# Overlap around the layer norms: first-tile transposes issued inside the last accumulation, and half of a weight remainder moved from the vector engine to GpSimd

A Trainium2 kernel in raw Bass, reviewed for correctness before it was run.

## The reference

~~~python
import math
import jax, jax.numpy as jnp
from jax import lax
import numpy as np
D_MODEL = 1024
BATCH = 1
SEQ = 256
DEPTH = 2
D_CONV = 256
CONV_WIDTH = 3
D_SSM = 256
SSM_GROUP = 16
N_SSM_GROUPS = D_SSM // SSM_GROUP
SSM_STATE = 64
DT_MIN = 1e-3
DT_MAX = 1e-1
N_Q_HEADS = 8
N_KV_HEADS = 2
HEAD_DIM = 64
D_ATTN = N_Q_HEADS * HEAD_DIM
D_KV = N_KV_HEADS * HEAD_DIM
WINDOW = 128
BLOCK = 128
N_BRANCH = 3
D_FF = 2816
ALPHA = (2 * DEPTH) ** 0.25
BETA = (8 * DEPTH) ** -0.25
LN_EPS = 1e-5
D_IN = 3 * D_CONV + D_SSM + D_ATTN + 2 * D_KV + N_BRANCH * D_MODEL
kernel_name = 'hybrid_gated_conv_s5_swa_macaron_deepnorm'
def layer_norm(x, g, b):
    xf = x.astype(jnp.float32)
    mu = jnp.mean(xf, axis=-1, keepdims=True)
    var = jnp.mean(jnp.square(xf - mu), axis=-1, keepdims=True)
    y = (xf - mu) * lax.rsqrt(var + LN_EPS)
    return (y * g.astype(jnp.float32) + b.astype(jnp.float32)).astype(x.dtype)
def swiglu(x, w_gate, w_up, w_down):
    return (jax.nn.silu(x @ w_gate) * (x @ w_up)) @ w_down
def short_conv_mixer(b_gate, c_gate, h, conv_w, conv_b):
    z = c_gate * h
    kern = conv_w[:, None, :].astype(z.dtype)
    y = lax.conv_general_dilated(z, kern, window_strides=(1,), padding=[(CONV_WIDTH - 1, 0)],
                                 dimension_numbers=('NWC', 'WIO', 'NWC'), feature_group_count=D_CONV)
    return b_gate * (y + conv_b)
def s5_mixer(u, a_re, a_im, log_dt, b_re, b_im, c_re, c_im, d_skip, w_glu):
    f32 = jnp.float32
    bsz, s, _ = u.shape
    uf = u.astype(f32).reshape(bsz, s, N_SSM_GROUPS, SSM_GROUP)
    lr = a_re.astype(f32)
    li = a_im.astype(f32)
    dt = jnp.exp(log_dt.astype(f32))[:, None]
    mag = jnp.exp(lr * dt)
    ang = li * dt
    abar_re = mag * jnp.cos(ang)
    abar_im = mag * jnp.sin(ang)
    nr = abar_re - 1.0
    ni = abar_im
    den = lr * lr + li * li
    coef_re = (nr * lr + ni * li) / den
    coef_im = (ni * lr - nr * li) / den
    br = b_re.astype(f32)
    bi = b_im.astype(f32)
    bbar_re = coef_re[..., None] * br - coef_im[..., None] * bi
    bbar_im = coef_re[..., None] * bi + coef_im[..., None] * br
    bu_re = jnp.einsum('bsgc,gpc->bsgp', uf, bbar_re)
    bu_im = jnp.einsum('bsgc,gpc->bsgp', uf, bbar_im)
    aa_re = jnp.broadcast_to(abar_re, bu_re.shape)
    aa_im = jnp.broadcast_to(abar_im, bu_im.shape)
    def combine(e1, e2):
        a1r, a1i, b1r, b1i = e1
        a2r, a2i, b2r, b2i = e2
        return (a2r * a1r - a2i * a1i,
                a2r * a1i + a2i * a1r,
                a2r * b1r - a2i * b1i + b2r,
                a2r * b1i + a2i * b1r + b2i)
    _, _, xs_re, xs_im = lax.associative_scan(combine, (aa_re, aa_im, bu_re, bu_im), axis=1)
    y = (jnp.einsum('bsgp,gcp->bsgc', xs_re, c_re.astype(f32))
         - jnp.einsum('bsgp,gcp->bsgc', xs_im, c_im.astype(f32)))
    y = y + d_skip.astype(f32).reshape(N_SSM_GROUPS, SSM_GROUP) * uf
    y = jax.nn.gelu(y.reshape(bsz, s, D_SSM))
    y = y * jax.nn.sigmoid(y @ w_glu.astype(f32))
    return y.astype(u.dtype)
def sliding_window_attention(q, k, v, sinks):
    f32 = jnp.float32
    bsz, s, _ = q.shape
    nb = s // BLOCK
    grp = N_Q_HEADS // N_KV_HEADS
    qb = q.astype(f32).reshape(bsz, nb, BLOCK, N_KV_HEADS, grp, HEAD_DIM) * (HEAD_DIM ** -0.5)
    kb = k.astype(f32).reshape(bsz, nb, BLOCK, N_KV_HEADS, HEAD_DIM)
    vb = v.astype(f32).reshape(bsz, nb, BLOCK, N_KV_HEADS, HEAD_DIM)
    pad = ((0, 0), (1, 0), (0, 0), (0, 0), (0, 0))
    kk = jnp.concatenate([jnp.pad(kb, pad)[:, :-1], kb], axis=2)
    vv = jnp.concatenate([jnp.pad(vb, pad)[:, :-1], vb], axis=2)
    scores = jnp.einsum('bnqhgd,bnkhd->bnhgqk', qb, kk)
    qpos = jnp.arange(BLOCK)[:, None] + BLOCK
    kpos = jnp.arange(2 * BLOCK)[None, :]
    diff = qpos - kpos
    band = (diff >= 0) & (diff < WINDOW)
    has_prev = (jnp.arange(nb) > 0)[:, None, None] | (kpos >= BLOCK)[None]
    mask = band[None] & has_prev
    scores = jnp.where(mask[None, :, None, None], scores, -jnp.inf)
    sink = sinks.astype(f32).reshape(N_KV_HEADS, grp)[None, None, :, :, None, None]
    m = jnp.maximum(jnp.max(scores, axis=-1, keepdims=True), sink)
    p = jnp.exp(scores - m)
    probs = p / (jnp.sum(p, axis=-1, keepdims=True) + jnp.exp(sink - m))
    out = jnp.einsum('bnhgqk,bnkhd->bnqhgd', probs, vv)
    return out.reshape(bsz, s, D_ATTN).astype(q.dtype)
def hybrid_mixer(x, w_in, conv_w, conv_b, ssm_a_re, ssm_a_im, ssm_log_dt, ssm_b_re, ssm_b_im,
                 ssm_c_re, ssm_c_im, ssm_d, ssm_w_glu, attn_sinks, w_br_conv, w_br_ssm, w_br_attn, w_out):
    bsz, s, _ = x.shape
    proj = x @ w_in
    widths = [D_CONV, D_CONV, D_CONV, D_SSM, D_ATTN, D_KV, D_KV]
    offs = [int(o) for o in np.cumsum(widths)]
    b_g, c_g, h, u, q, k, v, gates = jnp.split(proj, offs, axis=-1)
    y_conv = short_conv_mixer(b_g, c_g, h, conv_w, conv_b) @ w_br_conv
    y_ssm = s5_mixer(u, ssm_a_re, ssm_a_im, ssm_log_dt, ssm_b_re, ssm_b_im,
                     ssm_c_re, ssm_c_im, ssm_d, ssm_w_glu) @ w_br_ssm
    y_attn = sliding_window_attention(q, k, v, attn_sinks) @ w_br_attn
    g = jax.nn.sigmoid(gates).reshape(bsz, s, N_BRANCH, D_MODEL)
    merged = g[:, :, 0] * y_conv + g[:, :, 1] * y_ssm + g[:, :, 2] * y_attn
    return merged @ w_out
def setup_inputs(seed: int = 0) -> dict:
    key = jax.random.key(seed)
    ks = jax.random.split(key, 32)
    L = DEPTH
    def nrm(k, shape, scale):
        return jax.random.normal(k, shape, jnp.float32) * scale
    def gain(k):
        return 1.0 + nrm(k, (L, D_MODEL), 0.01)
    n_idx = jnp.arange(SSM_STATE, dtype=jnp.float32)
    return {
        'x': nrm(ks[0], (BATCH, SEQ, D_MODEL), 1.0),
        'ffn1_w_gate': nrm(ks[1], (L, D_MODEL, D_FF), D_MODEL ** -0.5),
        'ffn1_w_up': nrm(ks[2], (L, D_MODEL, D_FF), D_MODEL ** -0.5),
        'ffn1_w_down': nrm(ks[3], (L, D_FF, D_MODEL), BETA * D_FF ** -0.5),
        'ln1_g': gain(ks[4]),
        'ln1_b': nrm(ks[5], (L, D_MODEL), 0.01),
        'w_in': nrm(ks[6], (L, D_MODEL, D_IN), D_MODEL ** -0.5),
        'conv_w': nrm(ks[7], (L, CONV_WIDTH, D_CONV), CONV_WIDTH ** -0.5),
        'conv_b': nrm(ks[8], (L, D_CONV), 0.01),
        'ssm_a_re': -0.5 + nrm(ks[9], (L, N_SSM_GROUPS, SSM_STATE), 0.01),
        'ssm_a_im': jnp.pi * n_idx + nrm(ks[10], (L, N_SSM_GROUPS, SSM_STATE), 0.01),
        'ssm_log_dt': jax.random.uniform(ks[11], (L, N_SSM_GROUPS), jnp.float32,
                                         math.log(DT_MIN), math.log(DT_MAX)),
        'ssm_b_re': nrm(ks[12], (L, N_SSM_GROUPS, SSM_STATE, SSM_GROUP), (2 * SSM_GROUP) ** -0.5),
        'ssm_b_im': nrm(ks[13], (L, N_SSM_GROUPS, SSM_STATE, SSM_GROUP), (2 * SSM_GROUP) ** -0.5),
        'ssm_c_re': nrm(ks[14], (L, N_SSM_GROUPS, SSM_GROUP, SSM_STATE), SSM_STATE ** -0.5),
        'ssm_c_im': nrm(ks[15], (L, N_SSM_GROUPS, SSM_GROUP, SSM_STATE), SSM_STATE ** -0.5),
        'ssm_d': nrm(ks[16], (L, D_SSM), 1.0),
        'ssm_w_glu': nrm(ks[17], (L, D_SSM, D_SSM), D_SSM ** -0.5),
        'attn_sinks': nrm(ks[18], (L, N_Q_HEADS), 0.5),
        'w_br_conv': nrm(ks[19], (L, D_CONV, D_MODEL), D_CONV ** -0.5),
        'w_br_ssm': nrm(ks[20], (L, D_SSM, D_MODEL), D_SSM ** -0.5),
        'w_br_attn': nrm(ks[21], (L, D_ATTN, D_MODEL), D_ATTN ** -0.5),
        'w_out': nrm(ks[22], (L, D_MODEL, D_MODEL), BETA * D_MODEL ** -0.5),
        'ln2_g': gain(ks[23]),
        'ln2_b': nrm(ks[24], (L, D_MODEL), 0.01),
        'ffn2_w_gate': nrm(ks[25], (L, D_MODEL, D_FF), D_MODEL ** -0.5),
        'ffn2_w_up': nrm(ks[26], (L, D_MODEL, D_FF), D_MODEL ** -0.5),
        'ffn2_w_down': nrm(ks[27], (L, D_FF, D_MODEL), BETA * D_FF ** -0.5),
        'ln3_g': gain(ks[28]),
        'ln3_b': nrm(ks[29], (L, D_MODEL), 0.01),
    }
def reference(x, ffn1_w_gate, ffn1_w_up, ffn1_w_down, ln1_g, ln1_b, w_in, conv_w, conv_b,
              ssm_a_re, ssm_a_im, ssm_log_dt, ssm_b_re, ssm_b_im, ssm_c_re, ssm_c_im, ssm_d,
              ssm_w_glu, attn_sinks, w_br_conv, w_br_ssm, w_br_attn, w_out, ln2_g, ln2_b,
              ffn2_w_gate, ffn2_w_up, ffn2_w_down, ln3_g, ln3_b):
    for l in range(DEPTH):
        x = layer_norm(ALPHA * x + 0.5 * swiglu(x, ffn1_w_gate[l], ffn1_w_up[l], ffn1_w_down[l]),
                       ln1_g[l], ln1_b[l])
        mix = hybrid_mixer(x, w_in[l], conv_w[l], conv_b[l], ssm_a_re[l], ssm_a_im[l], ssm_log_dt[l],
                           ssm_b_re[l], ssm_b_im[l], ssm_c_re[l], ssm_c_im[l], ssm_d[l], ssm_w_glu[l],
                           attn_sinks[l], w_br_conv[l], w_br_ssm[l], w_br_attn[l], w_out[l])
        x = layer_norm(ALPHA * x + mix, ln2_g[l], ln2_b[l])
        x = layer_norm(ALPHA * x + 0.5 * swiglu(x, ffn2_w_gate[l], ffn2_w_up[l], ffn2_w_down[l]),
                       ln3_g[l], ln3_b[l])
    return x
_drawn_inputs = setup_inputs
def setup_inputs(seed=0):
    import zlib
    import numpy as np
    out = dict(_drawn_inputs(seed))
    spreads = {}
    factors = {'ln1_g': 3.669,
     'ln1_b': 3.439,
     'conv_b': 29.411,
     'ssm_a_re': 64.0,
     'ssm_a_im': 60.688,
     'ssm_log_dt': 62.656,
     'ssm_b_re': 64.0,
     'ssm_b_im': 64.0,
     'ssm_c_re': 64.0,
     'ssm_c_im': 64.0,
     'attn_sinks': 61.76,
     'ln2_g': 3.932,
     'ln2_b': 3.821,
     'ln3_g': 3.776,
     'ln3_b': 3.771}
    for name, (base, spread) in spreads.items():
        noise = np.random.default_rng([zlib.crc32(name.encode()), seed]).standard_normal(out[name].shape)
        drawn = base * np.exp(spread * noise) if base else spread * noise
        out[name] = __import__('jax').numpy.asarray(drawn.astype(out[name].dtype))
    for name, factor in factors.items():
        out[name] = (out[name] * factor).astype(out[name].dtype)
    return out
~~~

## The kernel before

This version passed the check below.

Parts that the change does not touch are left out, as marked.

~~~python
import math
from contextlib import ExitStack
import concourse.bass as bass
from concourse import mybir
F32 = mybir.dt.float32
F32R = mybir.dt.float32r
BF16 = mybir.dt.bfloat16
ALU = mybir.AluOpType
ACT = mybir.ActivationFunctionType
AX = mybir.AxisListType
P = 128
DEPTH, D, SEQ, DFF = 2, 1024, 256, 2816
KC = D // P
NT = SEQ // P
ALPHA = (2 * DEPTH) ** 0.25
EPS = 1e-5
UPPER_FIRST = (4, 5, 6, 7, 0, 1, 2, 3)
PAIRS = ((4, 5), (6, 7), (0, 1), (2, 3))
SLOTS = 3
CHUNK = 2048
STEPS = DFF // 256
FFN_CHUNKS = 3 * STEPS
PROJ_CHUNKS = 19
MIX_CHUNKS = PROJ_CHUNKS + 8
LAYER_CHUNKS = 2 * FFN_CHUNKS + MIX_CHUNKS
# ... lines 26 to 28 left out
GATE_PAIRS = 5
ATTN, CONV_SSM = (19, 21), (20, 22)
OUT = (23, 24, 25, 26)
K0 = (0, MIX0, FFN0[1])
OFF_B, OFF_C, OFF_H, OFF_U, OFF_Q, OFF_K, OFF_G = 0, 256, 512, 768, 1024, 1536, 1792
HD, HEADS = 64, 8
STATE_TILES = 8
MASKED = -3.0e38
TWO_PI_A = 6.28125
TWO_PI_B = 1.934051513671875e-3
TWO_PI = 2 * math.pi
TWO_PI_C = TWO_PI - TWO_PI_A - TWO_PI_B
ROUND = 1.5 * 2.0 ** 23
DMAS = [1] * LAYER_CHUNKS
# ... lines 43 to 49 left out
LANDED = [16 * sum(DMAS[_j] for _j in range(_k % SLOTS, _k + 1, SLOTS)) for _k in range(LAYER_CHUNKS)]
LANDED_LAYER = [16 * sum(DMAS[_s::SLOTS]) for _s in range(SLOTS)]
N_LN = 96
ROW_ARE, ROW_AIM, ROW_DT, ROW_CW, ROW_CB, ROW_D, N_SMALL = 0, 16, 32, 48, 60, 64, 68
# ... lines 54 to 64 left out
def trunk(nc, x, ffn1_w_gate, ffn1_w_up, ffn1_w_down, ln1_g, ln1_b, w_in, conv_w, conv_b,
# ... lines 66 to 69 left out
    with ctx:
        def sb(name, shape, dt=F32):
            return ctx.enter_context(nc.sbuf_tensor(name, shape, dt))
        def overlay(first, second):
            size = [sum(4 * math.prod(shape[1:]) for _, shape, _ in s) for s in (first, second)]
            held, brief = (second, first) if size[1] >= size[0] else (first, second)
            with ExitStack() as own:
                over = [own.enter_context(nc.sbuf_tensor(*a)) for a in brief]
# ... lines 78 to 141 left out
        ps = ctx.enter_context(nc.psum_tensor("ps", [P, 8, 512], F32))
        hid_dram = nc.dram_tensor("hid_dram", (4, 32, 4, P), F32, kind="Internal").ap()
        acc = ps[:, 0:4, :].rearrange("p (t h) n -> p t h n", t=NT)
        def sem(name):
            return ctx.enter_context(nc.semaphore(name))
# ... lines 147 to 234 left out
        dve_chain, pool_chain = sem("dve_chain"), sem("pool_chain")
        def cols(slot):
            return slot[:, :].rearrange("p (c n) -> p c n", c=KC)
        def wide(slot):
            return slot[:, :].rearrange("p (c n) -> p c n", c=2)
        def paired(slot):
            return slot[:, :].rearrange("p (c n) -> p c n", c=4)
        block = ctx.enter_context(nc.Block())
        @block.sync
        def _(sp):
            first = [w[0].rearrange("(c p) n -> p c n", p=P) for w in (ffn1_w_gate, ffn1_w_up)]
            def first_columns_of(c0, n, slot):
                for i in range(2):
                    yield (paired(raw[slot])[:, c0 % 4:c0 % 4 + n, i * 256:i * 256 + 256], first[i][:, c0:c0 + n, 0:256])
# ... lines 249 to 255 left out
            sp.sem_inc(used.sem, SLOTS)
            def load(l, k, parts, slot=None):
                slot = k % SLOTS if slot is None else slot
                sp.wait_ge(lo_made.sem, lo_made.at(l, k - SLOTS + 1))
                sp.sem_inc(carried, 1)
                for dst, src in parts(raw[slot]):
                    sp.dma_start(dst, src).then_inc(landed[slot], 16)
            def at_layer(w, l):
                return w[bass.ds(l, 1)].rearrange("a r n -> (a r) n")
# ... lines 265 to 407 left out
        def _(pe):
            mm = nc.tensor.matmul
            def take(l, k):
                pe.wait_ge(lo_made.sem, lo_made.at(l, k + 1))
            def project(slot, bank):
                h, w = cols(w_hi[slot]), cols(w_lo[slot])
                for m in range(2):
# ... lines 415 to 421 left out
            def by_token(t, c, hi, lo, o):
                h, w, tok = cols(hi)[:, c, :], cols(lo)[:, c, :], slice(t * P, t * P + P)
                mm(o, xT[:, c, 0, tok], h, start=c == UPPER_FIRST[0], stop=False, skip_group_check=True)
                mm(o, xT[:, c, 0, tok], w, start=False, stop=False, skip_group_check=True)
                return mm(o, xT[:, c, 1, tok], h, start=False, stop=c == UPPER_FIRST[-1], skip_group_check=True)
            def gate_up(hi, lo, t, c, bank):
                h, w = paired(hi)[:, c % 4, :], paired(lo)[:, c % 4, :]
                o, tok = ps[:, bank, :], slice(t * P, t * P + P)
                mm(o, xT[:, c, 0, tok], h, start=c == UPPER_FIRST[0], stop=False, skip_group_check=True)
                mm(o, xT[:, c, 0, tok], w, start=False, stop=False, skip_group_check=True)
                return mm(o, xT[:, c, 1, tok], h, start=False, stop=c == UPPER_FIRST[-1], skip_group_check=True)
            def first_gate_up(l, norm, t, p):
                pe.wait_ge(x_lo.sem, x_lo.at(l, 8 * norm + 4 * t + p + 1))
                hi, lo = (first_w_hi, first_w_lo) if p < 2 else (w_hi[0], w_lo[0])
                for c in PAIRS[p]:
                    last = gate_up(hi, lo, t, c, t)
                if t and p % 2:
                    last.then_inc(used.sem, 1)
            def accumulate(slot, buf, start=False, stop=False, tiles=range(NT), halves=((0, 1),)):
                h, w = wide(w_hi[slot]), wide(w_lo[slot])
                for t in tiles:
                    for half in halves:
                        for c in range(2):
                            tok = slice(t * P, t * P + P)
                            for left, right, first in ((rows_hi, h, True), (rows_hi, w, False), (rows_lo, h, False)):
                                for n in half:
                                    last = mm(acc[:, t, n, :], left[:, buf, c, tok], right[:, c, n * 512:n * 512 + 512],
                                              start=start and first and c == 0,
                                              stop=stop and left is rows_lo and c == 1, skip_group_check=True)
                        if half == (0,):
                            last.then_inc(acc_done.sem, 1)
                return last
            def transposes(l, norm, t):
                b = 6 - 2 * t
                for c in UPPER_FIRST:
                    if c % 4 == 0:
                        pe.wait_ge(xn_made.sem, xn_made.at(l, norm * 4 + 2 * t + (1 if c else 2)))
                    last = nc.tensor.transpose(ps[:, b + c // 4, (c % 4) * P:(c % 4) * P + P],
                                               xtok[:, t, c * P:c * P + P], ident[:, :])
                    if c == KC - 1:
                        last.then_inc(tp_upper.sem, 1)
                last.then_inc(tp_made.sem, 1)
            def gate_up_by_token(l, f, norm):
                k0 = FFN0[f]
                take(l, k0)
                first_gate_up(l, norm, 0, 0)
                first_gate_up(l, norm, 0, 1)
                pe.wait_ge(second_lo.sem, second_lo.at(l, 2 * f))
                first_gate_up(l, norm, 0, 2)
                transposes(l, norm, 1)
# ... lines 472 to 475 left out
            def gate_up_of_input():
                def zeros(n):
                    for _ in range(n):
                        mm(ps[:, 1, :], zero_b[:, 0:P], zero_b[:, :], start=True, stop=True, skip_group_check=True)
                def turn(t, upper):
                    for c in range(4):
                        k = 4 * upper + c
# ... lines 483 to 510 left out
                last.then_inc(used.sem, 1)
                pe.wait_ge(second_lo.sem, second_lo.at(0, 0))
                for upper in range(2):
                    if upper:
# ... lines 515 to 529 left out
            def ffn(l, f, norm, turn):
# ... lines 531 to 533 left out
                else:
                    gate_up_by_token(l, f, norm)
                def half(slot, upper):
                    for t in range(NT):
                        for c in range(4 * upper, 4 * upper + 4):
# ... lines 539 to 567 left out
                take(l, k0 + 3)
                half(0, 0)
                down(1)
                accumulate(1, 0, start=True).then_inc(used.sem, 1)
                with pe.Fori(2, STEPS - 1) as i:
                    step(i)
                    down(i)
                    accumulate(1, 0).then_inc(used.sem, 1)
                step(STEPS - 1).then_inc(half_used.sem, 1)
                turn_hidden(s0 + STEPS, 0, 6)
                down(STEPS - 1)
                accumulate(1, 0, tiles=(0,))
                turn_hidden(s0 + STEPS + 1, 1, 7)
                take(l, k0 + FFN_CHUNKS - 1)
                pe.wait_ge(h_lo.sem, h_lo.at(l, s0 + STEPS))
                accumulate(2, 1, stop=True, tiles=(0,), halves=((0,), (1,))).then_inc(acc_done.sem, 1)
                accumulate(1, 0, tiles=(1,)).then_inc(used.sem, 1)
                pe.wait_ge(h_lo.sem, h_lo.at(l, s0 + STEPS + 1))
                accumulate(2, 1, stop=True, tiles=(1,), halves=((0,),))
                turn()
                accumulate(2, 1, stop=True, tiles=(1,), halves=((1,),)).then_inc(used.sem, 1)
            for l in range(DEPTH):
                ffn(l, 0, -1, lambda: transposes(l, 0, 0))
                def first_products(t, p):
                    pe.wait_ge(x_lo.sem, x_lo.at(l, 4 * t + p + 1))
                    hi, lo = (kv_w_hi, kv_w_lo) if p < 2 else (w_hi[0], w_lo[0])
                    for c in PAIRS[p]:
                        last = gate_up(hi, lo, t, c, t)
                    if t and p % 2:
                        last.then_inc(used.sem, 1)
                take(l, MIX0 + KV)
                first_products(0, 0)
                first_products(0, 1)
                pe.wait_ge(second_lo.sem, second_lo.at(l, 1))
                first_products(0, 2)
                transposes(l, 0, 1)
                take(l, MIX0 + GS)
                first_products(0, 3)
# ... lines 606 to 738 left out
                last.then_inc(glu_done.sem, 1)
                def branch(half, y, kc, yc, bank, slot):
                    h, w = paired(w_hi[slot]), paired(w_lo[slot])
                    for t in range(NT):
# ... lines 743 to 749 left out
                def attention(half):
# ... lines 751 to 753 left out
                    else:
                        pe.wait_ge(ya_lo.sem, ya_lo.at(l, 2))
                        pe.wait_ge(yd_made.sem, yd_made.at(l, 1))
                    branch(half, y_attn, range(4), 0, 2, (MIX0 + ATTN[half]) % SLOTS).then_inc(used.sem, 1)
                def convolution(half):
                    take(l, MIX0 + CONV_SSM[half])
                    if half:
                        pe.wait_ge(br_read.sem, br_read.at(l, 2))
                    else:
                        pe.wait_ge(yc_lo.sem, yc_lo.at(l, 1))
                        pe.wait_ge(bu_made.sem, bu_made.at(l, 4))
                    branch(half, y_cs, range(2), 0, 6, (MIX0 + CONV_SSM[half]) % SLOTS).then_inc(conv_done.sem, 1)
                def states_out(half):
                    if half:
                        pe.wait_ge(br_read.sem, br_read.at(l, 3))
                    else:
                        pe.wait_ge(ys_lo.sem, ys_lo.at(l, 1))
                        pe.wait_ge(proj_read.sem, proj_read.at(l, PROJ_CHUNKS))
                    branch(half, y_cs, range(2, 4), 2, 4, (MIX0 + CONV_SSM[half]) % SLOTS).then_inc(used.sem, 1)
                def turn_sums(half):
                    pe.wait_ge(sum_made.sem, sum_made.at(l, half + 1))
                    for j in range(2):
                        for t in range(NT):
                            for m in range(2):
                                n = (2 * j + m) * P
                                at = m * SEQ + t * P
                                last = nc.tensor.transpose(ps[:, 6 * half + j, at:at + P], gates[:, half, t, n:n + P],
                                                           ident[:, :])
                        last.then_inc(sT_done.sem, 1)
                def output(j, tiles=range(NT), halves=((0, 1),)):
                    k = MIX0 + OUT[j]
                    take(l, k)
                    pe.wait_ge(sum_lo.sem, sum_lo.at(l, max(j, 1) + 1))
                    return accumulate(k % SLOTS, j % 2, start=j == 0, stop=j == 3, tiles=tiles, halves=halves)
                attention(0)
                convolution(0)
                states_out(0)
                attention(1)
                convolution(1)
                turn_sums(0)
                states_out(1)
                pe.wait_ge(br_read.sem, br_read.at(l, 4))
                output(0).then_inc(used.sem, 1)
                output(1, (0,))
                turn_sums(1)
                output(1, (1,)).then_inc(used.sem, 1)
                output(2, (0,))
                output(3, (0,), ((0,), (1,))).then_inc(acc_done.sem, 1)
                output(2, (1,)).then_inc(used.sem, 1)
                output(3, (1,), ((0,),))
                transposes(l, 1, 0)
                output(3, (1,), ((1,),)).then_inc(used.sem, 1)
                ffn(l, 1, 1, lambda: transposes(l, 2, 0) if l < DEPTH - 1 else None)
        @block.scalar
        def _(sc_):
            act_ = nc.scalar.activation
            def split(l, k, slot=None, land=None, after=None):
                s = k % SLOTS if slot is None else slot
                n = LANDED[k] if land is None else land
                sc_.wait_ge(landed[s], l * LANDED_LAYER[s] + n)
                sc_.wait_ge(used.sem, used.at(l, (k - SLOTS if after is None else after) + 1))
                nc.scalar.copy(w_hi[s][:, :], raw[s][:, :]).then_inc(hi_made.sem, 1)
            def split_halves(l, stage):
                k = K0[stage] + 1
                sc_.wait_ge(landed[1], l * LANDED_LAYER[1] + LANDED[k])
                sc_.wait_ge(used.sem, used.at(l, k - 1 - SLOTS + 1))
                for n, made in ((slice(0, CHUNK // 2), second_hi), (slice(CHUNK // 2, CHUNK), hi_made)):
                    nc.scalar.copy(w_hi[0][:, n], raw[1][:, n]).then_inc(made.sem, 1)
            def split_first(l, stage):
                sc_.wait_ge(landed[0], l * LANDED_LAYER[0] + LANDED[K0[stage]])
                hi = kv_w_hi if stage == 1 else first_w_hi
                nc.scalar.copy(hi[:, :], raw[0][:, :]).then_inc(hi_made.sem, 1)
            def silu(l, n, pair, bank=4, tiles=slice(0, NT)):
                sc_.wait_ge(*pair)
                act_(act[:, tiles, :], ps[:, bank + tiles.start:bank + tiles.stop, 0:256], ACT.Silu
# ... lines 829 to 846 left out
            def ffn(l, f, ahead):
# ... lines 848 to 850 left out
                if l == 0 and f == 0:
                    sc_.wait_ge(landed[2], LANDED[2])
                    nc.scalar.copy(w_hi[2][:, 0:CHUNK // 2], raw[2][:, 0:CHUNK // 2]).then_inc(third_hi, 1)
                    nc.scalar.copy(w_hi[2][:, CHUNK // 2:CHUNK], raw[2][:, CHUNK // 2:CHUNK]).then_inc(hi_made.sem, 1)
                else:
                    split(l, k0 + 2)
# ... lines 857 to 877 left out
            def x_split(ks, t):
                tok = slice(t * P, t * P + P)
                nc.scalar.copy(xT[:, ks, 0, tok], xTf[:, ks, tok]).then_inc(x_hi.sem, 1)
            def norm(l, norm_):
                def evacuate(t, p, n):
                    for c in PAIRS[p]:
# ... lines 884 to 886 left out
                    last.then_inc(xTf_act.sem, 1)
                    sc_.wait_ge(xTf_act.sem, xTf_act.at(l, norm_ * 6 + n))
                    x_split(slice(PAIRS[p][0], PAIRS[p][1] + 1), t)
                sc_.wait_ge(tp_upper.sem, tp_upper.at(l, norm_ * NT + 1))
                evacuate(0, 0, 1)
                evacuate(0, 1, 2)
                sc_.wait_ge(tp_made.sem, tp_made.at(l, norm_ * NT + 1))
                evacuate(0, 2, 3)
                evacuate(0, 3, 4)
                sc_.wait_ge(tp_upper.sem, tp_upper.at(l, norm_ * NT + 2))
                evacuate(1, 0, 5)
                evacuate(1, 1, 6)
                for p in (2, 3):
                    sc_.wait_ge(xTf_dve.sem, xTf_dve.at(l, norm_ * 2 + p - 1))
                    x_split(slice(PAIRS[p][0], PAIRS[p][1] + 1), 1)
            def turn_input():
# ... lines 903 to 912 left out
                for c in range(2):
                    nc.scalar.copy(paired(first_w_hi)[:, c, :], paired(raw[0])[:, c, :]).then_inc(first_hi, 1)
                cast(1, 1)
                sc_.wait_ge(landed[0], LANDED[0])
                nc.scalar.copy(paired(first_w_hi)[:, 2:4, :], paired(raw[0])[:, 2:4, :]).then_inc(hi_made.sem, 1)
                cast(0, 0)
                cast(1, 0)
                sc_.wait_ge(second_landed, 32)
                nc.scalar.copy(w_hi[0][:, 0:CHUNK // 2], raw[1][:, 0:CHUNK // 2]).then_inc(second_hi.sem, 1)
                sc_.wait_ge(landed[1], LANDED[1])
                nc.scalar.copy(w_hi[0][:, CHUNK // 2:CHUNK], raw[1][:, CHUNK // 2:CHUNK]).then_inc(hi_made.sem, 1)
            for l in range(DEPTH):
                if l == 0:
# ... lines 926 to 1074 left out
        def _(pool):
            links = Chain()
            tt, memset = nc.gpsimd.tensor_tensor, nc.gpsimd.memset
            memset(zero_b[:, :], 0.0).then_inc(zero_made, 1)
            memset(ident[:, :], 0.0).then_inc(pool_chain, 1)
            pool.wait_ge(pool_chain, links.next())
            nc.gpsimd.affine_select(out=ident[:, :], in_=ident[:, :], compare_op=ALU.not_equal, fill=1.0,
                                    base=0, pattern=[[-1, P]], channel_multiplier=1).then_inc(ident_made, 1)
            for tile in (mask[:, :], kz[:, :, :], vz[:, :, :, :], cT[:, :, :, :], cv_z[:, :, :]):
                memset(tile, 0.0).then_inc(pool_chain, 1)
                pool.wait_ge(pool_chain, links.next())
            memset(mhalf[:, :], -0.5).then_inc(pool_chain, 1)
            pool.wait_ge(pool_chain, links.next())
            nc.gpsimd.affine_select(out=mask[:, :], in_=mask[:, :], compare_op=ALU.is_ge, fill=MASKED,
                                    base=-1, pattern=[[1, 2 * P]], channel_multiplier=-1).then_inc(pool_chain, 1)
            pool.wait_ge(pool_chain, links.next())
            nc.gpsimd.affine_select(out=mask[:, :], in_=mask[:, :], compare_op=ALU.is_ge, fill=MASKED,
                                    base=P, pattern=[[-1, 2 * P]], channel_multiplier=1).then_inc(consts_made, 1)
            def deviations(l, norm_):
                for t in range(NT):
                    pool.wait_ge(var_made.sem, var_made.at(l, norm_ * NT + t + 1))
                    tt(rstd[:, t:t + 1], veps[:, t:t + 1], mhalf[:, :], ALU.pow).then_inc(rstd_made.sem, 1)
            for l in range(DEPTH):
                pool.wait_ge(cur_made.sem, cur_made.at(l, 1))
                n = 1
                while n < SEQ:
                    k = min(STATE_TILES, 512 // n)
                    for t in range(0, STATE_TILES, k):
                        tl = slice(t, t + k)
                        c, s = rot_c[:, tl, 0:n], rot_s[:, tl, 0:n]
                        cn = rot_c[:, tl, n - 1:n].to_broadcast([P, k, n])
                        sn = rot_s[:, tl, n - 1:n].to_broadcast([P, k, n])
                        t0, t1 = (tp[:, i].rearrange("p a t -> p (a t)")[:, 0:k * n].rearrange("p (k n) -> p k n", k=k)
                                  for i in range(2))
                        tt(t0, c, cn, ALU.mult).then_inc(pool_chain, 1)
                        pool.wait_ge(pool_chain, links.next())
                        tt(t1, s, sn, ALU.mult).then_inc(pool_chain, 1)
                        pool.wait_ge(pool_chain, links.next())
                        tt(rot_c[:, tl, n:2 * n], t0, t1, ALU.subtract).then_inc(pool_chain, 1)
                        pool.wait_ge(pool_chain, links.next())
                        tt(t0, s, cn, ALU.mult).then_inc(pool_chain, 1)
                        pool.wait_ge(pool_chain, links.next())
                        tt(t1, c, sn, ALU.mult).then_inc(pool_chain, 1)
                        pool.wait_ge(pool_chain, links.next())
                        tt(rot_s[:, tl, n:2 * n], t0, t1, ALU.add).then_inc(pool_chain, 1)
                        pool.wait_ge(pool_chain, links.next())
                    n *= 2
                pool.sem_inc(rot_made.sem, 1)
                deviations(l, 0)
                pool.wait_ge(proj_read.sem, proj_read.at(l, HH + 1))
                tt(cv_z[:, :, 2:SEQ + 2], cv_c[:, :, :], cv_h[:, :, :], ALU.mult).then_inc(cz_made.sem, 1)
                deviations(l, 1)
                deviations(l, 2)
        @block.vector
        def _(dve):
            links = Chain()
            tt, ts, stt = nc.vector.tensor_tensor, nc.vector.tensor_scalar, nc.vector.scalar_tensor_tensor
            copy = nc.vector.tensor_copy
            def f32(t):
                return t.bitcast(F32)
            def rest(l, k, slot=None):
                s = k % SLOTS if slot is None else slot
                dve.wait_ge(hi_made.sem, hi_made.at(l, k + 1))
                tt(w_lo[s][:, :], raw[s][:, :], f32(w_hi[s][:, :]), ALU.subtract).then_inc(lo_made.sem, 1)
            def rest_halves(l, stage):
                k = K0[stage] + 1
                def half(lower):
                    if lower:
                        dve.wait_ge(hi_made.sem, hi_made.at(l, k + 1))
                    else:
                        dve.wait_ge(second_hi.sem, second_hi.at(l, stage))
                    n, made = (slice(CHUNK // 2, CHUNK), lo_made) if lower else (slice(0, CHUNK // 2), second_lo)
                    tt(w_lo[0][:, n], raw[1][:, n], f32(w_hi[0][:, n]), ALU.subtract).then_inc(made.sem, 1)
                return half
            def rest_first(l, stage, between=None):
                dve.wait_ge(hi_made.sem, hi_made.at(l, K0[stage] + 1))
                hi, lo = (kv_w_hi, kv_w_lo) if stage == 1 else (first_w_hi, first_w_lo)
                for n in (slice(0, CHUNK // 2), slice(CHUNK // 2, CHUNK)):
                    last = tt(lo[:, n], raw[0][:, n], f32(hi[:, n]), ALU.subtract)
                    if between and n.start == 0:
                        between()
                last.then_inc(lo_made.sem, 1)
            def hidden(l, n, bank=4, tiles=slice(0, NT)):
                dve.wait_ge(silu_made.sem, silu_made.at(l, n))
                tt(hid[:, :, :].rearrange("p m (t n) -> p t m n", t=NT)[:, tiles],
# ... lines 1160 to 1172 left out
            def last_hidden_lo(l, n, t, bank):
                dve.wait_ge(h_hi.sem, h_hi.at(l, n))
                tok = slice(t * P, t * P + P)
                tt(rows_lo[:, 1, :, tok], ps[:, bank, :].rearrange("p (m t) -> p m t", m=2)[:, :, tok],
                   f32(rows_hi[:, 1, :, tok]), ALU.subtract).then_inc(h_lo.sem, 1)
            def ffn(l, f, early=None, late=None, second_step=None):
                k0, s0 = FFN0[f], f * (STEPS + 1)
                if l == 0 and f == 0:
# ... lines 1181 to 1211 left out
                return lambda: last_hidden_lo(l, s0 + STEPS + 1, 1, 7)
            def x_rest(l, norm_, t, p):
                dve.wait_ge(x_hi.sem, x_hi.at(l, norm_ * 8 + 4 * t + p + 1))
                ks, tok = slice(PAIRS[p][0], PAIRS[p][1] + 1), slice(t * P, t * P + P)
                tt(xT[:, ks, 1, tok], xTf[:, ks, tok], f32(xT[:, ks, 0, tok]), ALU.subtract).then_inc(x_lo.sem, 1)
            def norm(l, norm_, k, scale, second=None, final=False, gap=None):
                def residual(t, ns):
# ... lines 1219 to 1223 left out
                def deviation(t):
# ... lines 1225 to 1227 left out
                    dve.wait_ge(dve_chain, links.next())
                    ts(veps[:, t:t + 1], mv[:, t, 1:2], EPS / scale ** 2, None, ALU.add).then_inc(var_made.sem, 1)
                def normalise(t, at):
                    dve.wait_ge(rstd_made.sem, rstd_made.at(l, norm_ * NT + t + 1))
                    ts(xtok[:, t, at], xtok[:, t, at], mv[:, t, 0:1], rstd[:, t:t + 1], ALU.subtract, ALU.mult
                       ).then_inc(xn_made.sem, 1)
                def centred(t):
                    stt(xtok[:, t, :], xtok[:, t, :], mv[:, t, 0:1], gb[:, 0, :], ALU.subtract, ALU.mult
                        ).then_inc(dev_made, 1)
                    dve.wait_ge(dev_made, t + 1)
                    dve.wait_ge(rstd_made.sem, rstd_made.at(l, norm_ * NT + t + 1))
                def finished(t, at):
                    stt(xtok[:, t, at], xtok[:, t, at], rstd[:, t:t + 1], gb[:, 1, at], ALU.mult, ALU.add
                        ).then_inc(out_made, 1)
                def residual_stats(t, h, wait, between=None):
                    wait()
                    residual(t, slice(h, h + 1)).then_inc((res_made.sem if h else dve_chain), 1)
                    if between:
                        between()
                    if h:
                        dve.wait_ge(res_made.sem, res_made.at(l, norm_ * NT + t + 1))
                    else:
                        dve.wait_ge(dve_chain, links.next())
                def acc(n):
                    return lambda: dve.wait_ge(acc_done.sem, acc_done.at(l, 3 * norm_ + n))
                def last_used():
                    dve.wait_ge(used.sem, used.at(l, k + 1))
                residual_stats(0, 0, acc(1))
                stats(0, 0)
                residual_stats(0, 1, acc(2))
                stats(0, 1).then_inc(dve_chain, 1)
                deviation(0)
                if gap:
                    gap()
                if second:
                    second(0)
                if final:
                    dve.wait_ge(gb_landed.sem, gb_landed.at(DEPTH, 0))
                    centred(0)
                    finished(0, slice(0, D))
                else:
                    normalise(0, slice(D // 2, D))
                    normalise(0, slice(0, D // 2))
                def ahead(p):
                    if not final:
                        x_rest(l, norm_, 0, p)
                if second is not None:
                    second(1)
                    ahead(0)
                    residual_stats(1, 0, acc(3))
                    stats(1, 0)
                    ahead(1)
                    residual_stats(1, 1, last_used)
                    stats(1, 1).then_inc(dve_chain, 1)
                    ahead(2)
                    deviation(1)
                    ahead(3)
                else:
                    residual_stats(1, 0, acc(3))
                    stats(1, 0)
                    ahead(0)
                    residual_stats(1, 1, last_used)
                    ahead(1)
                    stats(1, 1).then_inc(dve_chain, 1)
                    ahead(2)
                    deviation(1)
# ... lines 1294 to 1297 left out
                if final:
                    centred(1)
                    finished(1, slice(0, D // 2))
                    finished(1, slice(D // 2, D))
            def turned(l, norm_):
                dve.wait_ge(tp_made.sem, tp_made.at(l, norm_ * NT + 2))
                for p in (2, 3):
                    for c in PAIRS[p]:
# ... lines 1306 to 1312 left out
            def turn_input():
                def low(t, upper, n):
                    ks, tok = (slice(4, KC) if upper else slice(0, 4)), slice(t * P, t * P + P)
                    dve.wait_ge(x_hi.sem, n)
                    tt(xT[:, ks, 1, tok], ps[:, 6 - 2 * t + upper, :].rearrange("p (c n) -> p c n", c=4),
                       f32(xT[:, ks, 0, tok]), ALU.subtract).then_inc(x_lo.sem, 2)
                def low_first(c):
                    return tt(paired(first_w_lo)[:, c, :], paired(raw[0])[:, c, :], f32(paired(first_w_hi)[:, c, :]),
# ... lines 1321 to 1325 left out
                low(1, 1, 4)
                dve.wait_ge(hi_made.sem, hi_made.at(0, 1))
                low_first(2).then_inc(first_lo, 1)
                low_first(3).then_inc(lo_made.sem, 1)
                low(0, 0, 6)
                low(1, 0, 8)
# ... lines 1332 to 1334 left out
            def third_of_input():
                for n, made, then in ((slice(0, CHUNK // 2), (third_hi, 1), third_lo),
                                      (slice(CHUNK // 2, CHUNK), (hi_made.sem, hi_made.at(0, 3)), lo_made.sem)):
                    dve.wait_ge(*made)
                    tt(w_lo[2][:, n], raw[2][:, n], f32(w_hi[2][:, n]), ALU.subtract).then_inc(then, 1)
            def rows_of_vectors():
                dve.wait_ge(small_landed, 16 * 12)
# ... lines 1342 to 1345 left out
            def vectors():
# ... lines 1347 to 1349 left out
                dve.wait_ge(pro_small, 1)
            def scaled_back(l, norm_):
                dve.wait_ge(gb_landed.sem, gb_landed.at(l, 2 * norm_ + 2))
                dve.wait_ge(tp_made.sem, tp_made.at(l, norm_ * NT + NT))
                gain, shift = (gb[:, n, :].rearrange("p (o d) -> p o d", o=1).to_broadcast([P, NT, D]) for n in (0, 1))
                tt(xtok[:, :, :], xtok[:, :, :], gain, ALU.mult).then_inc(dve_chain, 1)
                dve.wait_ge(dve_chain, links.next())
                tt(xtok[:, :, :], xtok[:, :, :], shift, ALU.add).then_inc(x_made.sem, 1)
            for l in range(DEPTH):
# ... lines 1359 to 1370 left out
                def discretise():
# ... lines 1372 to 1380 left out
                    dve.wait_ge(dve_chain, after(ts(sc[:, 5, :], sc[:, 4, :], 1.0 / TWO_PI, ROUND, ALU.mult, ALU.add)))
                    dve.wait_ge(dve_chain, after(ts(sc[:, 5, :], sc[:, 5, :], ROUND, None, ALU.subtract)))
                    for part in (TWO_PI_A, TWO_PI_B, TWO_PI_C):
                        dve.wait_ge(dve_chain, after(
# ... lines 1385 to 1396 left out
                    dve.wait_ge(dve_chain, after(tt(sc[:, 5, :], mag, cos, ALU.mult)))
                    dve.wait_ge(dve_chain, after(ts(sc[:, 5, :], sc[:, 5, :], 1.0, None, ALU.subtract)))
                    for o, a, b, op in ((coef_r, 5, 6, ALU.add), (coef_i, 6, 5, ALU.subtract)):
                        tt(sc[:, 0, :], sc[:, a, :], lr, ALU.mult)
# ... lines 1401 to 1439 left out
                def turn_in(q):
# ... lines 1441 to 1448 left out
                    tt(sw[:, q % 2, 0], td[:, :, 0, :], tp[:, :, 1, :], ALU.add)
                    tt(sw[:, q % 2, 1], td[:, :, 1, :], tp[:, :, 0, :], ALU.subtract).then_inc(dve_chain, 1)
                    dve.wait_ge(dve_chain, links.next())
                def scan(q):
# ... lines 1453 to 1469 left out
                def attn_rest(n, blk):
                    dve.wait_ge(ya_hi.sem, ya_hi.at(l, n))
                    tok = slice(blk * P, blk * P + P)
                    tt(y_attn[:, :, 1, tok], ps[:, 3, :].rearrange("p (m q) -> p m q", m=4),
                       f32(y_attn[:, :, 0, tok]), ALU.subtract).then_inc(ya_lo.sem, 1)
                def gated(n, b, half, done):
                    dve.wait_ge(*done)
# ... lines 1477 to 1485 left out
                def sum_rest(j):
                    dve.wait_ge(sum_hi.sem, sum_hi.at(l, j + 1))
                    bank = (0, 1, 6, 7)[j]
                    tt(rows_lo[:, j % 2], ps[:, bank, :].rearrange("p (m t) -> p m t", m=2), f32(rows_hi[:, j % 2]),
                       ALU.subtract).then_inc(sum_lo.sem, 1)
                def lo(k):
                    rest(l, MIX0 + k)
# ... lines 1493 to 1508 left out
                dve.wait_ge(dve_chain, links.next())
                ts(negm[:, :, :], mx[:, :, :], -1.0, None, ALU.mult).then_inc(dve_chain, 1)
                dve.wait_ge(dve_chain, links.next())
                tt(esink[:, :, :], both, negm[:, :, :], ALU.add).then_inc(negm_made.sem, 1)
# ... lines 1513 to 1550 left out
                dve.wait_ge(yc_hi.sem, yc_hi.at(l, 1))
                tt(y_cs[:, 0:2, 1, :], cv_h[:, :, :], f32(y_cs[:, 0:2, 0, :]), ALU.subtract).then_inc(yc_lo.sem, 1)
                attn_rest(2, 0)
                dve.wait_ge(c_done.sem, c_done.at(l, 2))
# ... lines 1555 to 1562 left out
                dve.wait_ge(ys_hi.sem, ys_hi.at(l, 1))
                tt(y_cs[:, 2:4, 1, :], td[:, 1], f32(y_cs[:, 2:4, 0, :]), ALU.subtract).then_inc(ys_lo.sem, 1)
                lo(21)
                dve.wait_ge(proj_read.sem, proj_read.at(l, PROJ_CHUNKS))
# ... lines 1567 to 1599 left out
_INPUTS = ["x", "ffn1_w_gate", "ffn1_w_up", "ffn1_w_down", "ln1_g", "ln1_b", "w_in", "conv_w", "conv_b",
# ... lines 1601 to 1603 left out
def kernel(**inputs):
# ... lines 1605 to 1609 left out
    for name in _INPUTS:
        a = np.ascontiguousarray(inputs[name])
        arrays[f"in_{name}"] = a
        args.append(nc.dram_tensor(f"in_{name}", a.shape, mybir.dt.from_np(a.dtype), kind="ExternalInput").ap())
    args.append(nc.dram_tensor("out", (1, SEQ, D), F32, kind="ExternalOutput").ap())
# ... lines 1615 to 1617 left out
~~~

## The change

The change shortens the critical path through each layer norm. The tensor engine now issues the first token tile's transposes between the two contraction chunks of an accumulation, through a `between` callback, instead of after it. The vector engine normalises tile 0 before it computes the first half of the next weight chunk's low part. The second half of that low part moves to GpSimd, which runs it behind the tile-0 reciprocal deviation in norms 0 and 2.

~~~diff
--- before.py
+++ after.py
@@ -436,9 +436,9 @@
                 for c in PAIRS[p]:
                     last = gate_up(hi, lo, t, c, t)
                 if t and p % 2:
                     last.then_inc(used.sem, 1)
-            def accumulate(slot, buf, start=False, stop=False, tiles=range(NT), halves=((0, 1),)):
+            def accumulate(slot, buf, start=False, stop=False, tiles=range(NT), halves=((0, 1),), between=None):
                 h, w = wide(w_hi[slot]), wide(w_lo[slot])
                 for t in tiles:
                     for half in halves:
                         for c in range(2):
@@ -447,8 +447,10 @@
                                 for n in half:
                                     last = mm(acc[:, t, n, :], left[:, buf, c, tok], right[:, c, n * 512:n * 512 + 512],
                                               start=start and first and c == 0,
                                               stop=stop and left is rows_lo and c == 1, skip_group_check=True)
+                            if between and c == 0:
+                                between()
                         if half == (0,):
                             last.then_inc(acc_done.sem, 1)
                 return last
             def transposes(l, norm, t):
@@ -582,10 +584,9 @@
                 pe.wait_ge(h_lo.sem, h_lo.at(l, s0 + STEPS))
                 accumulate(2, 1, stop=True, tiles=(0,), halves=((0,), (1,))).then_inc(acc_done.sem, 1)
                 accumulate(1, 0, tiles=(1,)).then_inc(used.sem, 1)
                 pe.wait_ge(h_lo.sem, h_lo.at(l, s0 + STEPS + 1))
-                accumulate(2, 1, stop=True, tiles=(1,), halves=((0,),))
-                turn()
+                accumulate(2, 1, stop=True, tiles=(1,), halves=((0,),), between=turn)
                 accumulate(2, 1, stop=True, tiles=(1,), halves=((1,),)).then_inc(used.sem, 1)
             for l in range(DEPTH):
                 ffn(l, 0, -1, lambda: transposes(l, 0, 0))
                 def first_products(t, p):
@@ -779,13 +780,14 @@
                                 at = m * SEQ + t * P
                                 last = nc.tensor.transpose(ps[:, 6 * half + j, at:at + P], gates[:, half, t, n:n + P],
                                                            ident[:, :])
                         last.then_inc(sT_done.sem, 1)
-                def output(j, tiles=range(NT), halves=((0, 1),)):
+                def output(j, tiles=range(NT), halves=((0, 1),), between=None):
                     k = MIX0 + OUT[j]
                     take(l, k)
                     pe.wait_ge(sum_lo.sem, sum_lo.at(l, max(j, 1) + 1))
-                    return accumulate(k % SLOTS, j % 2, start=j == 0, stop=j == 3, tiles=tiles, halves=halves)
+                    return accumulate(k % SLOTS, j % 2, start=j == 0, stop=j == 3, tiles=tiles, halves=halves,
+                                      between=between)
                 attention(0)
                 convolution(0)
                 states_out(0)
                 attention(1)
@@ -799,10 +801,9 @@
                 output(1, (1,)).then_inc(used.sem, 1)
                 output(2, (0,))
                 output(3, (0,), ((0,), (1,))).then_inc(acc_done.sem, 1)
                 output(2, (1,)).then_inc(used.sem, 1)
-                output(3, (1,), ((0,),))
-                transposes(l, 1, 0)
+                output(3, (1,), ((0,),), lambda: transposes(l, 1, 0))
                 output(3, (1,), ((1,),)).then_inc(used.sem, 1)
                 ffn(l, 1, 1, lambda: transposes(l, 2, 0) if l < DEPTH - 1 else None)
         @block.scalar
         def _(sc_):
@@ -1089,12 +1090,19 @@
                                     base=-1, pattern=[[1, 2 * P]], channel_multiplier=-1).then_inc(pool_chain, 1)
             pool.wait_ge(pool_chain, links.next())
             nc.gpsimd.affine_select(out=mask[:, :], in_=mask[:, :], compare_op=ALU.is_ge, fill=MASKED,
                                     base=P, pattern=[[-1, 2 * P]], channel_multiplier=1).then_inc(consts_made, 1)
-            def deviations(l, norm_):
+            def deviations(l, norm_, behind=None):
                 for t in range(NT):
                     pool.wait_ge(var_made.sem, var_made.at(l, norm_ * NT + t + 1))
                     tt(rstd[:, t:t + 1], veps[:, t:t + 1], mhalf[:, :], ALU.pow).then_inc(rstd_made.sem, 1)
+                    if behind and t == 0:
+                        behind()
+            def second_rest(l, k):
+                n = slice(CHUNK // 2, CHUNK)
+                pool.wait_ge(hi_made.sem, hi_made.at(l, k + 1))
+                pool.wait_ge(second_lo.sem, second_lo.at(l, 1 if k == MIX0 + 1 else 2))
+                tt(w_lo[0][:, n], raw[1][:, n], w_hi[0][:, n].bitcast(F32), ALU.subtract).then_inc(lo_made.sem, 1)
             for l in range(DEPTH):
                 pool.wait_ge(cur_made.sem, cur_made.at(l, 1))
                 n = 1
                 while n < SEQ:
@@ -1119,13 +1127,13 @@
                         tt(rot_s[:, tl, n:2 * n], t0, t1, ALU.add).then_inc(pool_chain, 1)
                         pool.wait_ge(pool_chain, links.next())
                     n *= 2
                 pool.sem_inc(rot_made.sem, 1)
-                deviations(l, 0)
+                deviations(l, 0, lambda: second_rest(l, MIX0 + 1))
                 pool.wait_ge(proj_read.sem, proj_read.at(l, HH + 1))
                 tt(cv_z[:, :, 2:SEQ + 2], cv_c[:, :, :], cv_h[:, :, :], ALU.mult).then_inc(cz_made.sem, 1)
                 deviations(l, 1)
-                deviations(l, 2)
+                deviations(l, 2, (lambda: second_rest(l + 1, 1)) if l < DEPTH - 1 else None)
         @block.vector
         def _(dve):
             links = Chain()
             tt, ts, stt = nc.vector.tensor_tensor, nc.vector.tensor_scalar, nc.vector.scalar_tensor_tensor
@@ -1258,22 +1266,21 @@
                 stats(0, 1).then_inc(dve_chain, 1)
                 deviation(0)
                 if gap:
                     gap()
-                if second:
-                    second(0)
                 if final:
                     dve.wait_ge(gb_landed.sem, gb_landed.at(DEPTH, 0))
                     centred(0)
                     finished(0, slice(0, D))
                 else:
                     normalise(0, slice(D // 2, D))
                     normalise(0, slice(0, D // 2))
+                if second:
+                    second(0)
                 def ahead(p):
                     if not final:
                         x_rest(l, norm_, 0, p)
                 if second is not None:
-                    second(1)
                     ahead(0)
                     residual_stats(1, 0, acc(3))
                     stats(1, 0)
                     ahead(1)
~~~

## The check

The check is the build for the chip, then a run in the instruction-level simulator with its race detector on. The run must end, and the outputs must be finite and agree with the reference within bounds. The ways it can end:

A. it passes
B. a data race: two accesses to the same memory (SBUF, PSUM or DRAM) that nothing orders, a PSUM bank conflict among them
C. a semaphore race: a wait that different increments can meet, or an increment or clear that is not ordered with a wait and can change what the wait sees
D. deadlock or hang: instructions wait on each other for ever, whether the build finds the cycle, the simulator stops, or the run times out
E. NaN or inf turns up in an output or on the way
F. wrong values: finite, but they differ from the reference by more than the check allows
G. a read of memory that was never written or still holds another tile's data, or an access out of bounds
H. the build refuses the kernel: no space, an operand or instruction that the hardware rules do not allow, or a check of the builder such as low-precision accumulation
I. the chip stops the program with an error

## The review, before the run

**Transposes inside `accumulate`.** Each caller passes one tile and `halves=((0,),)`, so `between` runs once, after `c == 0`. The open groups are `acc[:, 1, 0, :]` and `acc[:, 1, 1, :]`, which are banks 2 and 3. `transposes(l, norm, 0)` writes banks 6 and 7, so no accumulation bits are disturbed. `last` is reassigned by the `c == 1` matmuls, so `acc_done` still marks the end of the half.

The earlier readers of banks 6 and 7 are closed by waits before the call. These are `h_lo.at(l, s0 + STEPS + 1)` in the FFN and `sum_lo.at(l, max(j, 1) + 1)` in the mixer.

The new blocking point holds back `acc_done` number 3. `normalise(0, ...)` needs only `acc(1)` and `acc(2)`, and `acc(3)` is waited on later. There is no cycle here.

**Norm 1.** Pool gets no `behind` there. The old `norm` had a separate branch for `second is None` that still calls `ahead`. The hidden call leaves a little doubt.

**`w_lo[0]`, `w_hi[0]`, `raw[1]` on Pool.** ACT waits on `landed[1]` and `used` before writing `w_hi[0]`. Pool's `hi_made` wait inherits both. `raw[1]` is reloaded only after `lo_made`. Pool raises `lo_made` after waiting on `second_lo`, so DVE's read of the first half is covered too. Operands and shapes match the DVE form.

**`lo_made` now has two producers.** The increment for chunk K0 comes from `rest_first`, which should precede `second(0)` on DVE. The `second_lo` wait therefore orders Pool after it. The increment for K0+2 follows `normalise(1, ...)`, which needs `rstd_made` from a Pool instruction issued after `second_rest`. Each Q7 core takes Pool instructions in order and an instruction completes only when all eight cores have (the Trainium skill, GPSIMD Engine Reference), so completions keep that order.

**Norm 0, layer 0.** MIX0 is 33, and Pool waits for `second_lo.at(0, 1)`. DVE's `second(0)` supplies it and needs nothing from the blocked Pool instruction. This part proceeds.

**Norm 2, layer 0: the doubtful place.** The call is `second_rest(l + 1, 1)`. With k = 1 the guard is `second_lo.at(l, 1 if k == MIX0 + 1 else 2)`, so it becomes `second_lo.at(1, 2)`.

The second argument is a stage number everywhere else. PE waits on `second_lo.at(l, 2 * f)` for the FFNs, `second_lo.at(l, 1)` for the mixer and `second_lo.at(0, 0)` for the input. `K0 = (0, MIX0, FFN0[1])` gives stages 0, 1 and 2. Chunk 1 of layer 1 is stage 0, so the matching value is `at(1, 0)`.

There are three increments per layer, and `at(0, 0)` must mean the first one. So `at(l, s)` is 3l + s + 1, and the guard asks for 6.

- Layer 0 gives three increments: input, mixer and second FFN.
- `second(0)` in norm 2 gives the fourth.
- The fifth and sixth come from layer 1's mixer and second FFN.

Pool is stopped before the t = 1 trip of `deviations(0, 2, ...)`, so `rstd[:, 1:2]` for norm 2 is never made. DVE stops in `normalise(1, ...)` on `rstd_made`. PE, in layer 1's `gate_up_by_token`, passes `second_lo.at(1, 0)` = 4 and stops in `transposes(l, norm, 1)` on `xn_made`. Layer 1's mixer is never reached, so increments five and six never happen.

A lower offset in the hidden counter does not rescue this. If `at(1, 2)` were reachable here, PE's wait on `at(1, 0)` would have been two increments too weak in the version that passed.

**Numerics.** The subtraction is the same in float32. Nothing new is rounded.

The least trusted place is the `else 2` in `second_rest`.

A 4%, B 3%, C 4%, D 84%, E 0%, F 1%, G 1%, H 3%, I 0%.

Forecast: D

## The result

The version deadlocked.

~~~text
DeadlockException: Deadlock detected!
simulate(): machine quiescent with 53 timeline(s) still parked — deadlock:
  core 0 I-2682: parked on DeviceAcquire { device: Engine { engine: PE, component: WAIT_STAGE }, role: OTHER, parts: DeviceParts { mask: 65535, mode: 0 } }
  core 0 I-2682: parked on SemWait { wait: SyncWait { sync_type: semaphore, id: 139, ant_name: Some("xn_made"), wait_mode: sem_ge_imm, wait_value: Some(11), wait_reg: None }, receive_overhead_ns: 29 }
  core 0 I-2683: parked on DeviceAcquire { device: Engine { engine: PE, component: WAIT_STAGE }, role: OTHER, parts: DeviceParts { mask: 65535, mode: 0 } }
  core 0 I-2684: parked on DeviceAcquire { device: Engine { engine: PE, component: WAIT_STAGE }, role: OTHER, parts: DeviceParts { mask: 65535, mode: 0 } }
  core 0 I-2685: parked on DeviceAcquire { device: Engine { engine: PE, component: WAIT_STAGE }, role: OTHER, parts: DeviceParts { mask: 65535, mode: 0 } }
  core 0 I-2687: parked on DeviceAcquire { device: Engine { engine: PE, component: WAIT_STAGE }, role: OTHER, parts: DeviceParts { mask: 65535, mode: 0 } }
  core 0 I-2688: parked on DeviceAcquire { device: Engine { engine: PE, component: WAIT_STAGE }, role: OTHER, parts: DeviceParts { mask: 65535, mode: 0 } }
  core 0 I-2689: parked on DeviceAcquire { device: Engine { engine: PE, component: WAIT_STAGE }, role: OTHER, parts: DeviceParts { mask: 65535, mode: 0 } }
  core 0 I-2690: parked on DeviceAcquire { device: Engine { engine: PE, component: WAIT_STAGE }, role: OTHER, parts: DeviceParts { mask: 65535, mode: 0 } }
  core 0 I-459: parked on SemWait { wait: SyncWait { sync_type: semaphore, id: 125, ant_name: Some("lo_made"), wait_mode: sem_ge_imm, wait_value: Some(98), wait_reg: None }, receive_overhead_ns: 0 }
  core 0 I-4910: parked on SemWait { wait: SyncWait { sync_type: semaphore, id: 141, ant_name: Some("tp_upper"), wait_mode: sem_ge_imm, wait_value: Some(8), wait_reg: None }, receive_overhead_ns: 8 }
  core 0 I-4911: parked on DeviceAcquire { device: Engine { engine: Activation, component: WAIT_STAGE }, role: OTHER, parts: DeviceParts { mask: 65535, mode: 0 } }
  core 0 I-4913: parked on DeviceAcquire { device: Engine { engine: Activation, component: WAIT_STAGE }, role: OTHER, parts: DeviceParts { mask: 65535, mode: 0 } }
  core 0 I-4914: parked on DeviceAcquire { device: Engine { engine: Activation, component: WAIT_STAGE }, role: OTHER, parts: DeviceParts { mask: 65535, mode: 0 } }
  core 0 I-4915: parked on DeviceAcquire { device: Engine { engine: Activation, component: WAIT_STAGE }, role: OTHER, parts: DeviceParts { mask: 65535, mode: 0 } }
[cut]
~~~

## The repair

A later version passed the same check. Against the failing version:

~~~diff
--- before.py
+++ after.py
@@ -1094,19 +1094,19 @@
             def deviations(l, norm_, behind=None):
                 for t in range(NT):
                     pool.wait_ge(var_made.sem, var_made.at(l, norm_ * NT + t + 1))
                     tt(rstd[:, t:t + 1], veps[:, t:t + 1], mhalf[:, :], ALU.pow).then_inc(rstd_made.sem, 1)
                     if behind and t == 0:
                         behind()
             def second_rest(l, k):
                 n = slice(CHUNK // 2, CHUNK)
                 pool.wait_ge(hi_made.sem, hi_made.at(l, k + 1))
-                pool.wait_ge(second_lo.sem, second_lo.at(l, 1 if k == MIX0 + 1 else 2))
+                pool.wait_ge(second_lo.sem, second_lo.at(l, 1 if k == MIX0 + 1 else 0))
                 tt(w_lo[0][:, n], raw[1][:, n], w_hi[0][:, n].bitcast(F32), ALU.subtract).then_inc(lo_made.sem, 1)
             for l in range(DEPTH):
                 pool.wait_ge(cur_made.sem, cur_made.at(l, 1))
                 n = 1
                 while n < SEQ:
                     k = min(STATE_TILES, 512 // n)
                     for t in range(0, STATE_TILES, k):
                         tl = slice(t, t + k)
                         c, s = rot_c[:, tl, 0:n], rot_s[:, tl, 0:n]
~~~

## Why

The fault is the guard in `second_rest`: `pool.wait_ge(second_lo.sem, second_lo.at(l, 1 if k == MIX0 + 1 else 2))`. The second argument of `second_lo.at` is a stage. `K0 = (0, MIX0, FFN0[1])` numbers the first FFN 0, the mixer 1 and the second FFN 2. PE follows this with `second_lo.at(l, 2 * f)` and `second_lo.at(l, 1)`.

The mixer call, `second_rest(l, MIX0 + 1)`, gets stage 1, which is right. The norm 2 call is `second_rest(l + 1, 1)`, for chunk 1 of the next layer's first FFN. That is stage 0, but the `else` arm asks for stage 2 of that layer.

The order of events in layer 0, norm 2:

- Pool computes `rstd` for tile 0. It then enters `second_rest(1, 1)` and waits on `second_lo.at(1, 2)`. The `tt` that makes `rstd` for tile 1 comes later in Pool's code.
- DVE runs `normalise(0, ...)`, then `second(0)`, which supplies the stage 0 increment of layer 1. Later it needs `rstd_made` for tile 1. The increments for stages 1 and 2 of layer 1 lie beyond that point in DVE's code.

Pool therefore waits for increments that DVE gives only after work that waits for Pool. Counting from the visible waits, with three increments per layer and the definition of `at` left out, the guard wants the sixth and only four have been made.

The message fits. PE is parked on `xn_made` with value 11. Norms 0 and 1 give eight increments and tile 0 of norm 2 gives two, so 11 is the upper half of tile 1. In code order this is `transposes(l, norm, 1)` inside `gate_up_by_token`, with l = 1 and norm = -1: 12 - 4 + 2 + 1 = 11. That call stands after `second_lo.at(l, 2 * f)`, so stage 0 of layer 1 had already arrived.

This also clears Pool's earlier wait on `hi_made`. In `split_halves` the two copies follow each other with no wait between them, and the first had finished.

ACT's wait on `tp_upper` with value 8 fits tile 1 of the same norm, if the input's two turns count first. The `lo_made` wait of 98 fits the load of layer 1's chunk 4 into `raw[1]`, if the counter starts at `SLOTS` (3 + 93 + 2). That load needs the increment `second_rest` was to give. Both offsets are defined in lines left out.

The repair changes only `else 2` to `else 0`. The guard becomes `second_lo.at(1, 0)`, which `second(0)` meets on DVE before DVE needs `rstd` for tile 1. It still holds Pool's `lo_made` increment behind DVE's first half, which is what SP's reload of `raw[1]` relies on, so this is a cure and not a silencing. The transposes moved through `between`, the later `second(0)` and the Pool subtraction itself stay as they were, and that version passed.

Pool's own parked line is not among those printed, and neither is the value of `second_lo`. That Pool stood on this wait follows from the code and from the one-token repair.

## On a chip

The same program would hang on a chip, because Pool waits for a semaphore count that only instructions behind its own result can supply. This rests on the code and on the Trainium skill's page Debugging Trainium Hangs, which lists unsatisfiable semaphore waits among the causes of hangs; no chip run is shown.

## The review in hindsight

The forecast was right, and for the right cause. The deciding step was to put the actual arguments into the guard, "With k = 1 the guard is `second_lo.at(l, 1 if k == MIX0 + 1 else 2)`, so it becomes `second_lo.at(1, 2)`", and to compare that with the stage numbers in `K0` and in PE's waits. The count of six wanted against four available then settled it.

The review also foretold where PE would stop, in `transposes(l, norm, 1)` on `xn_made`, past `second_lo.at(1, 0)`. The printed value 11 agrees.

At least two steps of that argument rested on lines left out: the formula 3l + s + 1 for the counter, and the place of `normalise(1, ...)` on DVE. Both were inferred from the visible waits, and the run is consistent with them. The doubt it left over norm 1 was closed by the repaired version passing with that part unchanged.

## What to carry to other kernels

When work moves to another engine with a new wait, put each caller's real arguments into that wait and check them against the same semaphore's other uses. An index that means a stage in one place must mean the same stage here. Then list what the waiting engine still has to produce after the wait, and ask whether the awaited increment comes before or after the first consumer of it. A wait placed in the middle of a loop, such as between two tiles, also holds back the later trips.
